# A change to a kernel

A Trainium2 kernel in raw Bass. Each change is traced through the code before it is run; then its result is given, and at the end why.

## The inputs

From the reference program:

~~~python
D_MODEL = 1024
BATCH = 1
SEQ = 2048
DEPTH = 2
DEC_BATCH = 1
DEC_SEQ = 64
PAST_LEN = 1024
CHUNK = 64
Q_BLOCK = 128
EPS = 1e-6
ROPE_BASE = 10000.0
MLA_HEADS = 8
QK_NOPE = 64
QK_ROPE = 32
V_HEAD = 64
Q_LORA = 384
KV_LORA = 256
M_HEADS = 4
M_DK = 64
M_DV = 128
G_HEADS = 8
G_DK = 128
G_DV = 128
CONV_W = 4
MIX_A = MLA_HEADS * V_HEAD + M_HEADS * M_DV
MIX_C = G_HEADS * G_DV
G_CONV_CH = 2 * G_HEADS * G_DK + G_HEADS * G_DV
IN_A_SIZES = (Q_LORA, KV_LORA, QK_ROPE, M_HEADS * M_DK, M_HEADS * M_DK, M_HEADS * M_DV,
              M_HEADS, M_HEADS, M_HEADS * M_DV, MIX_A)
IN_C_SIZES = (G_CONV_CH, G_HEADS, G_HEADS, MIX_C)
IN_A_DIM = sum(IN_A_SIZES)
IN_C_DIM = sum(IN_C_SIZES)
kernel_name = 'hybrid_mla_mlstm_gdn_stream_step'
~~~

The reference program's inputs, by name, type and shape:

~~~text
x_prompt: float32 [1, 2048, 1024]
x_sample: float32 [1, 64, 1024]
c_prompt: float32 [1, 1024]
c_sample: float32 [1, 1024]
cache_kv_latent: float32 [1, 1024, 256]
cache_k_rope: float32 [1, 1024, 32]
state_mlstm_C: float32 [1, 4, 64, 128]
state_mlstm_n: float32 [1, 4, 64]
state_mlstm_m: float32 [1, 4]
state_gdn_S: float32 [1, 8, 128, 128]
state_gdn_conv: float32 [1, 3, 3072]
a_w_ada: float32 [1024, 3072]
a_b_ada: float32 [3072]
a_g_norm: float32 [1024]
a_w_in: float32 [1024, 3240]
a_g_q_a: float32 [384]
a_w_q_b: float32 [384, 8, 96]
a_g_kv_a: float32 [256]
a_w_kv_b: float32 [256, 8, 128]
a_b_i: float32 [4]
a_b_f: float32 [4]
a_g_out: float32 [4, 128]
a_w_out: float32 [1024, 1024]
c_w_ada: float32 [1024, 3072]
c_b_ada: float32 [3072]
c_g_norm: float32 [1024]
c_w_in: float32 [1024, 4112]
c_w_conv: float32 [4, 3072]
c_a_log: float32 [8]
c_dt_bias: float32 [8]
c_g_out: float32 [128]
c_w_out: float32 [1024, 1024]
g_final: float32 [1024]
~~~

## The kernel

This version passes the check below. Parts that the changes do not touch are left out, as marked.

~~~python
from contextlib import ExitStack
import concourse.bass as bass
from concourse import mybir
F32 = mybir.dt.float32
ALU = mybir.AluOpType
ACT = mybir.ActivationFunctionType
AXX = mybir.AxisListType.X
P = 128
D = 1024
SEQ = 2048
DEC = 64
PAST = 1024
KD = D // P
NT = SEQ // P
NP = PAST // P
TS = NT
EPS = 1e-6
H, DN, DR, DV = 8, 64, 32, 64
DQ = DN + DR
# ... lines 20 to 23 left out
C_Q, C_KV, C_G, C_MQ, C_MV, C_MO, C_Z, W_A = 0, 384, 672, 680, 1192, 1704, 2216, 3240
D_MQ, D_G = 672, 1696
# ... lines 26 to 28 left out
CONST_NAMES = ["ident", "upto", "after", "neg", "diag", "ones"]
BATCHES = [[4 * k + j for j in range(4)] for k in range(NT // 4)] + [[TS]]
SOLVED = 2
def rows(t):
    return DEC if isinstance(t, int) and t == TS else P
class Chain:
    def __init__(self, eng, sem, per_round=0):
        self.eng, self.sem, self.n, self.base, self.k = eng, sem, per_round, 0, 0
# ... lines 37 to 39 left out
    def link(self, ins):
        self.k += 1
        ins.then_inc(self.sem, 1)
        self.eng.wait_ge(self.sem, self.base + self.k)
# ... lines 44 to 53 left out
class Modulation:
    def __init__(self, nc, ctx, K, pre, ps):
# ... lines 56 to 59 left out
        self.ps = ps
        self.ps_row = ctx.enter_context(nc.psum_tensor(pre + "ps_row", [P, 512], F32))
        self.w_in = [nc.alloc_semaphore(f"{pre}wada_in{j}") for j in range(2)]
        self.row_done, self.row_out, self.turned, self.own = (
            nc.alloc_semaphore(pre + n) for n in ("row_done", "row_out", "mod_turned", "mod_own"))
# ... lines 65 to 67 left out
    def rows(self, pe, j):
        nc = self.nc
        pe.wait_ge(self.w_in[j], 16)
        for k in range(KD):
            for q in (2 * j, 2 * j + 1):
                mm = nc.tensor.matmul(self.ps_row[32 * q:32 * q + 2, :], self.K["silu_c"][:, k:16:KD],
                                      self.w[j][:, k, q % 2 * 512:(q % 2 + 1) * 512],
                                      start=(k == 0), stop=(k == KD - 1))
        mm.then_inc(self.row_done, 1)
    def turn(self, pe):
        nc = self.nc
        pe.wait_ge(self.row_out, 4)
        for b in range(16):
            mm = nc.tensor.transpose(self.ps[:, 2 * b:2 * b + 2], self.row[:, b * P:(b + 1) * P],
                                     self.K["consts"][0:2, 0, 0:2])
        mm.then_inc(self.turned, 1)
# ... lines 84 to 88 left out
        nc, K, ch, mt = self.nc, self.K, Chain(dve, self.own), self.mt
# ... lines 90 to 96 left out
class Past:
    def __init__(self, nc, ctx, K):
        self.nc, self.K = nc, K
        def sb(name, shape):
            return ctx.enter_context(nc.sbuf_tensor("b_" + name, shape, F32))
# ... lines 102 to 106 left out
        self.kT = sb("kT", [DQ, H, PAST])
        self.v = sb("v", [P, NP, H * DV])
        self.pst, self.psv, self.psk = (
            [ctx.enter_context(nc.psum_tensor(f"b_ps{i}{u}", [P, 512], F32)) for u in range(2)] for i in range(3))
        (self.w_in, self.c_in, self.turned, self.turned_out, self.v_done, self.v_out, self.k_done, self.k_out,
         self.st_v, self.st_k, self.own) = (nc.alloc_semaphore("b_" + n) for n in (
# ... lines 113 to 125 left out
    def turn(self, pe, t):
        nc, ident, pst = self.nc, self.K["consts"][:, 0, :], self.pst[t % 2]
        if t == 0:
            pe.wait_ge(self.c_in, 32)
        if t >= 2:
            pe.wait_ge(self.k_out, t - 1)
        for k in range(2):
            nc.tensor.transpose(pst[:, k * P:(k + 1) * P], self.c[:, t, k * P:(k + 1) * P], ident)
        nc.tensor.transpose(pst[:DR, 256:256 + P], self.kr[:, t, :], ident).then_inc(self.turned, 1)
# ... lines 135 to 156 left out
    def turned_to(self, dve, t):
        nc, pst = self.nc, self.pst[t % 2]
# ... lines 159 to 162 left out
    def vector(self, dve, t):
        nc, kT, psk = self.nc, self.kT, self.psk[t % 2]
# ... lines 165 to 174 left out
def setup(nc, io, sc, K):
    with ExitStack() as ctx:
        def sb(name, shape):
            return ctx.enter_context(nc.sbuf_tensor(name, shape, F32))
# ... lines 179 to 191 left out
        def _(sp):
            sp.dma_start(K["cs"][:, :, :], io["cos_sin"].rearrange("p (t c) -> p t c", c=DR)).then_inc(consts_in, 16)
            sp.dma_start(K["consts"][:, :, :], io["consts"].rearrange("p (c n) -> p c n", n=P)).then_inc(consts_in, 16)
            at = 0
# ... lines 196 to 233 left out
        def _(pe):
            ident = K["consts"][:, 0, :]
# ... lines 236 to 284 left out
        for dst, c0 in ((wk, 0), (wv, DN)):
            sp.dma_start(dst[:, k, :].rearrange("p (h d) -> p h d", d=DN),
                         w[k * P:(k + 1) * P, :, c0:c0 + DN]).then_inc(loaded, 16)
def project_a(nc, io, sc, K):
    with ExitStack() as ctx:
        def sb(name, shape):
            return ctx.enter_context(nc.sbuf_tensor("a_" + name, shape, F32))
        def sem(name):
            return nc.alloc_semaphore("a_" + name)
# ... lines 294 to 310 left out
        qT = sb("qT", [DQ, H, P])
        kT = sb("kT", [DQ, H, P])
# ... lines 313 to 319 left out
        pst = [ctx.enter_context(nc.psum_tensor(f"a_pst{i}", [P, 4, P], F32)) for i in range(2)]
        psp = [ctx.enter_context(nc.psum_tensor(f"a_psp{i}", [P, 512], F32)) for i in range(2)]
        bank = [ctx.enter_context(nc.psum_tensor(f"a_bank{i}", [P, 512], F32)) for i in range(4)]
# ... lines 323 to 341 left out
        ident = K["consts"][:, 0, :]
        block = ctx.enter_context(nc.Block())
        @block.sync
        def _(sp):
            names = list(PARTS)
            for name, (c0, c1) in PARTS.items():
# ... lines 348 to 352 left out
                s0 = D_MQ if name == "mlstm" else c0
# ... lines 354 to 411 left out
        def _(pe):
# ... lines 413 to 424 left out
            def proj(t, u, name, c0, w):
                n = rows(t)
                o, done = claim(name, t)
                weights, at = (w_lat, c0) if c0 < C_MQ else (w_in, c0 - C_MQ)
# ... lines 429 to 436 left out
            def body(t, u, i, nxt):
# ... lines 438 to 485 left out
                nc.tensor.transpose(psp[1][:DR, 256:256 + n], qf[:n, H, DN:], ident[:n, :n]).then_inc(krT_done, 1)
# ... lines 487 to 496 left out
        def _(act):
            ch = Chain(act, act_own, 1)
            def square_x(t, u, i):
# ... lines 500 to 502 left out
                nc.scalar.activation(junk[:n, :], x[u][:n, :], ACT.Square, scale=float(D) ** -0.5,
                                     accum_out=xs[:n, 0:1]).then_inc(x_squared, 1)
                act.wait_ge(x_squared, t + 1)
            def turned_x(t, u):
                n = rows(t)
                s = PROMPT if n == P else SAMPLE
                for k in range(KD):
                    if k % 4 == 0:
                        act.wait_ge(xT_done, 2 * t + 1 + k // 4)
                    ins = nc.scalar.activation(hT[u][:, k, :n], pst[k // 4][:, k % 4, :n], ACT.Identity,
                                               bias=K["shift"][:, 0, k, s:s + 1], scale=K["scale"][:, 0, k, s:s + 1])
# ... lines 514 to 521 left out
            def body(t, u, i, nxt):
# ... lines 523 to 549 left out
                for half in range(2):
                    o, free = take(f"q{half}", t)
                    nc.scalar.activation(qf[:n, half * 4:half * 4 + 4, :],
                                         o[:n, 0:384].rearrange("p (h d) -> p h d", d=DQ), ACT.Copy,
                                         scale=float(DQ) ** -0.5).then_inc(free, 1)
# ... lines 555 to 569 left out
                act.dma_start(sc["qT"][:, :, bass.ds(t * P, n)], qT[:, :, :n]).then_inc(st_q, 16)
                act.wait_ge(kT_out, t + 1)
                act.dma_start(sc["kT"][:, :, bass.ds(t * P, n)], kT[:, :, :n]).then_inc(st_k, 16)
            tile_rounds(act, body)
        @block.vector
        def _(dve):
            ch = Chain(dve, dve_own, 14)
            def scale_x(t, u):
                n = rows(t)
                dve.wait_ge(x_squared, t + 1)
                nc.vector.tensor_scalar(xs[:n, 1:2], xs[:n, 0:1], EPS, None, ALU.add).then_inc(x_mean, 1)
# ... lines 581 to 589 left out
            def body(t, u, i, nxt):
# ... lines 591 to 603 left out
                nc.vector.tensor_scalar(ls[:n, 2:4], ls[:n, 0:2], EPS, None, ALU.add).then_inc(lat_mean, 1)
# ... lines 605 to 639 left out
                nc.vector.tensor_tensor(x2, rt[:n, 2], rt[:n, 3], ALU.add).then_inc(roped, 1)
                o, free = take("kT", t)
# ... lines 642 to 644 left out
                ch.link(nc.vector.tensor_copy(kT[0:DN, 0:H:2, :n], o[0:DN]))
                nc.vector.tensor_copy(kT[0:DN, 1:H:2, :n], o[DN:P]).then_inc(free, 1)
                dve.wait_ge(z_tanh, 2 * (t + 1))
                ch.link(nc.vector.tensor_scalar(tz[:n, 2, :], tz[:n, 2, :], 1.0, 0.5, ALU.add, ALU.mult))
# ... lines 649 to 654 left out
                nc.vector.tensor_copy(kT[DN:DQ, :, :n],
                                      psp[1][:DR, 256:256 + n].unsqueeze(1).broadcast_to([DR, H, n])).then_inc(kT_out, 1)
                if n == P:
                    o, free = take("ada", t)
                    dve.wait_ge(ada_in[u], 64 * (i + 1))
                    for g in range(2):
                        ins = nc.vector.tensor_tensor(b_ada[u][:, g * P:(g + 1) * P], o[32 * g:32 * g + 2, 0:P],
                                                      b_ada[u][:, g * P:(g + 1) * P], ALU.add)
                    ins.then_inc(free, 1)
            tile_rounds(dve, body)
def attend(nc, io, sc, K):
    with ExitStack() as ctx:
        def sb(name, shape):
# ... lines 668 to 682 stand in the diff
        o_sb = [sb(f"o{u}", [P, 512]) for u in range(2)]
# ... lines 684 to 697 stand in the diff
            sem(n) for n in ("o_full", "oT_out", "o_back", "o_out", "den_own"))
        stored = [sem(f"stored{u}") for u in range(2)]
        (m_init, m_init_in, m_qkv_in, m_abs, m_log, m_lf, m_sums, m_sums_out, m_w, m_wr, m_wr_out, m_pm, m_pend, m_pend_out,
         m_pmT, m_M, m_args, m_Mr, m_Mr_out) = (
            sem(n) for n in ("m_init", "m_init_in", "m_qkv_in", "m_abs", "m_log", "m_lf", "m_sums", "m_sums_out", "m_w", "m_wr",
                             "m_wr_out", "m_pm", "m_pend", "m_pend_out", "m_pmT", "m_M", "m_args", "m_Mr", "m_Mr_out"))
        lf, lt, cum, tot, w, M, prev, mend, pend, ex, wr, pm, Mr, zr, low, zero, negI = (
# ... lines 705 to 749 stand in the diff
        def _(sp):
            def load_q(k):
# ... lines 752 to 784 stand in the diff
        @block.gpsimd
        def _(pool):
# ... lines 787 to 792 stand in the diff
            put(prev[:, 0, :], 0.0, 4)
            put(K["m_C0"][:, :, :], 0.0, 5)
            for u in range(M_RING):
                put(K[f"m_vx{u}"][:, :, MV:], 1.0, 6 + u)
            with nc.allow_non_contiguous_dma(reason="normalisers, 256 values"):
                pool.dma_start(prev[:, TS, :], io["state_mlstm_m"].rearrange("a h -> (a h)").partition_broadcast(P)).then_inc(m_init_in, 16)
                for b in range(2):
                    half = slice(b * MK, (b + 1) * MK)
                    pool.dma_start(K["m_C1"][half, :, 0:MV], io["state_mlstm_C"].rearrange("(a b) k v -> b k a v", b=2)[b]).then_inc(m_init_in, 16)
                    pool.dma_start(K["m_C1"][half, :, MV:], io["state_mlstm_n"].rearrange("(a b) k -> b k a", b=2)[b].unsqueeze(2)).then_inc(m_init_in, 16)
            for k, t in enumerate(order):
                n = rows(t)
                if k >= 2:
                    pool.wait_ge(o_out, k - 1)
                pool.dma_start(gt[k % 2][:n, :], sc["ym"][t * P:t * P + n, S_G:S_G + 512]).then_inc(gt_in[k % 2], 16)
                if k >= 1:
                    m = rows(order[k - 1])
                    r = order[k - 1] * P
                    pool.wait_ge(o_out, k)
                    pool.dma_start(sc["mix"][r:r + m, 0:512], o_sb[(k - 1) % 2][:m, :]).then_inc(stored[(k - 1) % 2], 16)
            pool.wait_ge(o_out, NT + 1)
            pool.dma_start(sc["mix"][SEQ - P:SEQ, 0:512], o_sb[NT % 2][:, :]).then_inc(stored[NT % 2], 16)
            for u in range(2):
                pool.wait_ge(stored[u], 16 * ((NT + 2 - u) // 2))
            pool.wait_ge(m_init_in, 80)
# ... lines 818 to 856 stand in the diff
                        elif t % 4 == 0:
# ... lines 858 to 864 stand in the diff
                for j in js:
                    w = width(t, j)
# ... lines 867 to 875 stand in the diff
                pe.wait_ge(oT_out, k + 1)
                for pair in range(4):
                    mm = nc.tensor.transpose(pso[k % 2][:n, pair, :], oT[:, pair, :n], ident)
                mm.then_inc(o_back, 1)
            def gates(s):
                if s == 16:
                    pe.wait_ge(m_lf, 1)
                    nc.tensor.matmul(free_a[:, 0:COLS], upto, flat(lf), start=True, stop=True)
                    nc.tensor.matmul(free_a[:, 128:128 + COLS], ones, flat(lf), start=True, stop=True).then_inc(m_sums, 1)
                if s == 20:
                    pe.wait_ge(m_w, 1)
                    nc.tensor.transpose(free_b[0:COLS, 0:P], flat(w), ident).then_inc(m_wr, 1)
                if s == 24:
                    pe.wait_ge(m_pm, 1)
                    pe.wait_ge(m_sums_out, 1)
# ... lines 891 to 935 stand in the diff
                return nc.scalar.activation(out, src, ACT.Copy)
            def gates(s):
                if s == 12:
                    act.wait_ge(m_abs, 1)
                    nc.scalar.activation(lt[:, :, :], lt[:, :, :], ACT.Exp, scale=-1.0).then_inc(m_log, 1)
                    act.wait_ge(m_log, 1)
                    nc.scalar.activation(lt[:, :, :], lt[:, :, :], ACT.Ln, bias=1.0).then_inc(m_log, 1)
                if s == 30:
                    act.wait_ge(m_args, 1)
# ... lines 945 to 971 stand in the diff
                        act.wait_ge(o_back, k)
                    nc.scalar.activation(oT[:, :, :n], pso[k % 2][:, :, :n], ACT.Copy).then_inc(oT_out, 1)
        @block.vector
        def _(dve):
            ch = Chain(dve, den_own)
            f, li = K["mif"][:, :, MH:], K["mif"][:, :, 0:MH]
            def gates(s):
                if s == 10:
                    nc.vector.scalar_tensor_tensor(lt[:, :, :], f, -1.0, f, ALU.mult, ALU.max).then_inc(m_abs, 1)
                    ch.link(nc.vector.tensor_scalar(lf[:, :, :], f, 0.0, None, ALU.min))
                    ch.link(nc.vector.tensor_scalar(negI[:, :], ident[0:COLS, 0:COLS], -1.0, None, ALU.mult))
                if s == 14:
                    dve.wait_ge(m_log, 2)
                    ch.link(nc.vector.tensor_tensor(lf[:, :, :], lf[:, :, :], lt[:, :, :], ALU.subtract))
                    nc.vector.memset(lf[DEC:P, TS, :], 0.0).then_inc(m_lf, 1)
                if s == 18:
                    dve.wait_ge(m_sums, 1)
                    ch.link(nc.vector.tensor_copy(flat(cum), free_a[:, 0:COLS]))
                    nc.vector.tensor_copy(flat(tot), free_a[:, 128:128 + COLS]).then_inc(m_sums_out, 1)
                    ch.link(nc.vector.tensor_tensor(w[:, :, :], li, cum[:, :, :], ALU.subtract))
                    nc.vector.memset(w[DEC:P, TS, :], -1e30).then_inc(m_w, 1)
                if s == 22:
                    dve.wait_ge(m_wr, 1)
                    nc.vector.tensor_copy(wr[:, :], free_b[0:COLS, 0:P]).then_inc(m_wr_out, 1)
                    dve.wait_ge(m_wr_out, 1)
                    dve.wait_ge(m_init, 5 + M_RING)
                    nc.vector.tensor_tensor_scan(pm[:, :], zr[:, :], wr[:, :], low[:, :], ALU.add, ALU.max).then_inc(m_pm, 1)
                if s == 26:
                    dve.wait_ge(m_pend, 1)
                    nc.vector.tensor_copy(flat(pend), free_a[:, 0:COLS]).then_inc(m_pend_out, 1)
                    dve.wait_ge(m_pend_out, 1)
                    dve.wait_ge(m_sums_out, 1)
                    ch.link(nc.vector.tensor_tensor(lt[:, :, :], pend[:, :, :], tot[:, :, :], ALU.add))
                    for h in range(MH):
                        ch.link(nc.vector.tensor_tensor_scan(mend[:, 0:NT, h], tot[:, 0:NT, h], lt[:, 0:NT, h], zero[:, :],
                                                             ALU.add, ALU.max))
                    ch.link(nc.vector.tensor_copy(prev[:, 1:NT, :], mend[:, 0:NT - 1, :]))
                    dve.wait_ge(m_init_in, 80)
                    ch.link(nc.vector.tensor_tensor(mend[:, TS, :], prev[:, TS, :], tot[:, TS, :], ALU.add))
                    ch.link(nc.vector.tensor_tensor(mend[:, TS, :], mend[:, TS, :], lt[:, TS, :], ALU.max))
                    dve.wait_ge(m_pmT, 1)
                    nc.vector.tensor_tensor(flat(M), free_b[:, 0:COLS], flat(prev), ALU.max).then_inc(m_M, 1)
# ... lines 1014 to 1018 left out
                    nc.vector.scalar_tensor_tensor(ex[:, :, 12:16], M[:, :, :], -1.0, cum[:, :, :], ALU.mult,
                                                   ALU.subtract).then_inc(m_args, 1)
                if s == 30:
                    dve.wait_ge(m_Mr, 1)
                    nc.vector.tensor_copy(Mr[:, :], free_a[0:COLS, 0:P]).then_inc(m_Mr_out, 1)
# ... lines 1024 to 1060 stand in the diff
                    ch.link(nc.vector.tensor_tensor(o_sb[u][:n, :].rearrange("p (h d) -> p h d", d=DV),
                                                    pso[u][:n, :, :].rearrange("p a (b d) -> p (a b) d", d=DV),
                                                    den[:n, u, :].unsqueeze(2).broadcast_to([n, H, DV]), ALU.mult))
                    dve.wait_ge(gt_in[u], 16 * (k // 2 + 1))
                    nc.vector.tensor_tensor(o_sb[u][:n, :], o_sb[u][:n, :], gt[u][:n, :], ALU.mult).then_inc(o_out, 1)
def mlstm(nc, io, sc, K):
    with ExitStack() as ctx:
        def sb(name, shape):
            return ctx.enter_context(nc.sbuf_tensor("m_" + name, shape, F32))
        def sem(name):
            return nc.alloc_semaphore("m_" + name)
        TILES = NT + 1
        COLS = TILES * MH
# ... lines 1074 to 1082 left out
        qT, kT, qwT = (sb(n, [P, MH // 2, P]) for n in ("qT", "kT", "qwT"))
# ... lines 1084 to 1090 left out
        bank = [ctx.enter_context(nc.psum_tensor(f"m_bank{i}", [P, 512], F32)) for i in range(8)]
# ... lines 1092 to 1100 left out
        ident, negm = (K["consts"][:, CONST_NAMES.index(n), :] for n in ("ident", "neg"))
        BANK = {"num0": 0, "qwT": 0, "num1": 1, "mixT0": 1, "C": 2, "qk1": 3, "y0": 4, "turn": 5, "y1": 5, "D": 6, "mixT1": 6,
                "qk0": 7}
        order = [(n, 0) for n in ("turn", "qk0", "qk1", "D")] + [("turn", 1), ("qwT", 0)]
# ... lines 1105 to 1134 left out
        def place(h):
# ... lines 1136 to 1188 left out
        def _(pe):
# ... lines 1190 to 1207 left out
            def scores(t):
                n = rows(t)
                banks = [claim(pe, f"qk{b}", t) for b in range(2)]
# ... lines 1211 to 1242 left out
            def numerators(t):
# ... lines 1244 to 1246 left out
                banks = [claim(pe, f"num{b}", t) for b in range(2)]
# ... lines 1248 to 1297 left out
        def _(act):
            def turned(t):
# ... lines 1300 to 1304 left out
                nc.scalar.activation(kT[:, :, :n], by_head(o[:, 2 * P:], n), ACT.Copy, scale=MK ** -0.5).then_inc(free, 1)
# ... lines 1306 to 1429 left out
def project_c(nc, io, sc, K):
    with ExitStack() as ctx:
        def sb(name, shape):
            return ctx.enter_context(nc.sbuf_tensor("d_" + name, shape, F32))
        def sem(name):
            return nc.alloc_semaphore("d_" + name)
# ... lines 1436 to 1438 left out
        THIRDS = [(0, 352), (352, 696), (696, AB + D)]
# ... lines 1440 to 1455 left out
        pst = [ctx.enter_context(nc.psum_tensor(f"d_pst{i}", [P, 4, P], F32)) for i in range(2)]
        bank = [ctx.enter_context(nc.psum_tensor(f"d_bank{i}", [P, 512], F32)) for i in range(3)]
# ... lines 1458 to 1461 left out
        turned = [sem(f"turned{b}") for b in range(2)]
        turned_out = [sem(f"turned_out{b}") for b in range(2)]
# ... lines 1464 to 1474 left out
        ident = K["consts"][:, 0, :]
# ... lines 1476 to 1486 left out
        def put_block(r, b):
            turn = Item("turn", r, b)
# ... lines 1489 to 1519 left out
        blocks = [w for w in work if w.kind == "block"]
# ... lines 1521 to 1525 left out
        def gate_columns(w):
            c0, c1 = THIRDS[w.b]
# ... lines 1528 to 1607 left out
        def _(pe):
# ... lines 1609 to 1611 left out
            for w in work:
# ... lines 1613 to 1634 left out
                elif w.kind == "z":
                    c0, c1 = THIRDS[w.b]
# ... lines 1637 to 1657 left out
        def _(act):
            last = len(parts) - 1
            def load_w(*which):
                for j in which:
                    c0, c1 = parts[j]
# ... lines 1663 to 1668 left out
            for w in work:
                n = w.n
                if w.kind == "norm":
# ... lines 1672 to 1678 left out
                    nc.scalar.activation(xn[w.k % 2][:n, :], x[w.k % AHEAD][:n, :], ACT.Square, scale=float(D) ** -0.5,
                                         accum_out=xs[:n, 0:1]).then_inc(x_squared, 1)
# ... lines 1681 to 1781 left out
class Solver:
# ... lines 1783 to 1786 left out
        def sb(name, shape):
            return ctx.enter_context(nc.sbuf_tensor(pre + name, shape, F32))
# ... lines 1789 to 1797 left out
    def tiles(self, k):
# ... lines 1799 to 1814 left out
    def turn(self, act, k):
        n, s = 32 * len(self.batches[k]), self.SQ
        act.wait_ge(self.T_ready, k + 1)
        if k >= 1:
            act.wait_ge(self.st_TT, 16 * k)
        self.nc.scalar.activation(self.TT[:n, :].rearrange("p (s i) -> p s i", i=s),
                                  self.T[k % self.bufs][:n, 0:1024].rearrange("p (i s) -> p s i", s=s), ACT.Copy).then_inc(self.TT_ready, 1)
    def begin(self, dve):
        self.ch = Chain(dve, self.own)
# ... lines 1824 to 1826 left out
    def at(self, a, n, r0, c0, rows_, cols_):
        return a[:n, 0:1024].rearrange("p (s i) -> p s i", i=self.SQ)[:, r0:r0 + rows_, c0:c0 + cols_]
# ... lines 1829 to 1881 left out
def local(nc, io, sc, K):
    with ExitStack() as ctx:
        def sb(name, shape):
            return ctx.enter_context(nc.sbuf_tensor("l_" + name, shape, F32))
        def sem(name):
            return nc.alloc_semaphore("l_" + name)
# ... lines 1888 to 1890 left out
        kT, qT = ([sb(f"{n}{v}", [P, GH, P]) for v in range(LOADS)] for n in ("kT", "qT"))
# ... lines 1892 to 1899 left out
        bank = [ctx.enter_context(nc.psum_tensor(f"l_bank{i}", [P, 512], F32)) for i in range(8)]
        filled = [sem(f"filled{b}") for b in range(8)]
        freed = [sem(f"freed{b}") for b in range(8)]
        par_d, par_a, own, decayed, masked, squared, next_in, cleared = (
            sem(n) for n in ("par_d", "par_a", "own", "decayed", "masked", "squared", "next_in", "cleared"))
        kT_in, qT_in = ([sem(f"{n}_in{v}") for v in range(LOADS)] for n in ("kT", "qT"))
# ... lines 1906 to 1908 left out
        order = [("sums", 0)]
# ... lines 1910 to 2030 left out
        def _(act):
# ... lines 2032 to 2045 left out
            def decays(t):
                m = M[t % 2]
                for c in GR:
# ... lines 2049 to 2052 left out
                    for h in range(4):
                        ins = nc.scalar.activation(m[:, 4 * c + h, :], o[:, h * P:(h + 1) * P], ACT.Relu, scale=-1.0,
                                                   bias=Gc[:, t, 4 * c + h:4 * c + h + 1])
# ... lines 2056 to 2126 left out
def recur(nc, io, sc, K):
    with ExitStack() as ctx:
        def sb(name, shape):
            return ctx.enter_context(nc.sbuf_tensor("r_" + name, shape, F32))
        def sem(name):
            return nc.alloc_semaphore("r_" + name)
# ... lines 2133 to 2135 left out
        qT, aT, z = ([sb(f"{n}{u}", [P, GH, P]) for u in range(2)] for n in ("qT", "aT", "z"))
        kT, TT, Tc, nA = K["n_kT"], K["n_TT"], K["n_Tc"], K["n_nA"]
# ... lines 2138 to 2152 left out
        bank = [ctx.enter_context(nc.psum_tensor(f"r_bank{i}", [P, 512], F32)) for i in range(8)]
# ... lines 2154 to 2156 left out
            [sem(f"{n}_in{u}") for u in range(2)] for n in ("kT", "qT", "lv", "aT", "kv", "z", "x"))
# ... lines 2158 to 2162 left out
        ident = K["consts"][:, 0, :]
# ... lines 2164 to 2168 left out
        order = [(n, 0) for n in LEVELS]
# ... lines 2170 to 2592 left out
        sc = {"ym": scratch("ym", (T, S_W)), "v": scratch("v", (T, H * DV)), "kT": scratch("kT", (DQ, H, T)),
              "qT": scratch("qT", (DQ, H, T)), "pv": scratch("pv", (PAST, H * DV)),
              "pkT": scratch("pkT", (DQ, H, PAST)), "x1": scratch("x1", (T, D)),
              "mix": scratch("mix", (T, D)), "qkv": scratch("qkv", (SEQ + P, GC)), "z": scratch("z", (T, D)), "gate": scratch("gate", (2, D)), "ada": scratch("ada", (2, 3 * D)),
              "g_T": scratch("g_T", ((NT + 1) * 32, 1024)), "g_TTd": scratch("g_TTd", ((NT + 1) * 32, 1024))}
# ... lines 2598 to 2666 left out
~~~

## The check

Each version is built for the chip and then run in the instruction-level simulator with its race detector on. The run must end, and the outputs must be finite and agree with the reference within bounds. A version can fail by a data race, a semaphore race, a deadlock, NaN or inf, wrong values, a read of memory that it has not written, or a refusal by the build. The simulator fills memory that was never written with NaN and refuses most reads of bytes that still belong to an earlier tile.

## Change 1, to the kernel above

~~~diff
--- before.py
+++ after.py
@@ -668,15 +668,15 @@
             return ctx.enter_context(nc.sbuf_tensor("c_" + name, shape, F32))
         def sem(name):
             return nc.alloc_semaphore("c_" + name)
-        HALF = 8
-        kT = sb("kT", [DQ, H, SEQ + DEC])
+        MASKED = DQ + 1
+        kT = sb("kT", [MASKED, H, SEQ + DEC])
         v = sb("v", [P, NT + 1, H * DV])
-        q = [sb(f"q{u}", [DQ, H, P]) for u in range(2)]
-        prob = [sb(f"prob{u}", [P, SEQ]) for u in range(2)]
+        q = [sb(f"q{u}", [MASKED, H, P]) for u in range(2)]
+        prob = [sb(f"prob{u}", [P, SEQ]) for u in range(3)]
         probT = [sb(f"probT{u}", [P, NT, P]) for u in range(4)]
-        part = sb("part", [P, 2, 2])
-        negmax = sb("negmax", [P, 2])
-        sums = [sb(f"sums{u}", [P, H, 2]) for u in range(2)]
+        part = sb("part", [P, 4, 2])
+        negmax = sb("negmax", [P, 4])
+        sums = [sb(f"sums{u}", [P, H, 2]) for u in range(3)]
         den = sb("den", [P, 2, H])
         gt = [sb(f"gt{u}", [P, 512]) for u in range(2)]
         oT = sb("oT", [P, 4, P])
@@ -684,14 +684,15 @@
         ps = ctx.enter_context(nc.psum_tensor("c_ps", [P, SEQ], F32))
         pst = [ctx.enter_context(nc.psum_tensor(f"c_pst{i}", [P, 4, P], F32)) for i in range(2)]
         pso = [ctx.enter_context(nc.psum_tensor(f"c_pso{i}", [P, 4, P], F32)) for i in range(2)]
-        s_keys_in = [sem(f"s_keys_in{h}") for h in range(H)]
+        s_keys_in = [sem(f"s_keys_in{h}") for h in range(2)]
+        first_keys_in, q_set, mask_set = (sem(n) for n in ("first_keys_in", "q_set", "mask_set"))
         s_vals_in = sem("s_vals_in")
         keys_in = [sem(f"keys_in{g}") for g in range(4)]
         vals_in = [sem(f"vals_in{g}") for g in range(4)]
         q_in = [sem(f"q_in{u}") for u in range(2)]
         gt_in = [sem(f"gt_in{u}") for u in range(2)]
-        scored, expd, part_max, row_max, masked = (
-            sem(n) for n in ("scored", "expd", "part_max", "row_max", "masked"))
+        scored, expd, part_max, row_max = (
+            sem(n) for n in ("scored", "expd", "part_max", "row_max"))
         turned = sem("turned")
         turned_out = [sem(f"turned_out{b}") for b in range(2)]
         o_full, oT_out, o_back, o_out, den_own = (
@@ -705,45 +706,70 @@
             K["m_" + n] for n in ("lf", "lt", "cum", "tot", "w", "M", "prev", "mend", "pend", "ex", "wr", "pm", "Mr", "zr",
                                   "low", "zero", "negI"))
         COLS = (NT + 1) * MH
-        free_a, free_b = ps[:, 512:1024], ps[:, 1536:2048]
+        free_a, free_b = ps[:, 1536:1792], ps[:, 1792:2048]
         upto, ones = (K["consts"][:, CONST_NAMES.index(n), :] for n in ("upto", "ones"))
         def flat(a):
             return a[:, :, :].rearrange("p t h -> p (t h)")
-        order = [TS] + list(range(NT))
-        N = H * len(order)
+        order = [0, 1, 2, 3, TS] + list(range(4, NT))
         keys = {t: (PAST + DEC if t == TS else (t + 1) * P) for t in order}
         tiles = {t: -(-keys[t] // P) for t in order}
-        pieces = {t: 2 if tiles[t] > HALF else 1 for t in order}
+        chunks = {t: -(-tiles[t] // 4) for t in order}
+        pieces = {t: 2 if chunks[t] > 2 else 1 for t in order}
         groups = {t: -(-tiles[t] // 4) for t in order}
         col0 = {t: PAST if t == TS else 0 for t in order}
         def at(t):
             return order.index(t)
-        def head(s):
-            return order[s // H], s % H
-        piece_no, group_no, place, before_at, mask_no, parts_no = {}, {}, {}, {}, {}, {}
-        last_at, n_mask, n_part = {}, 0, 0
+        units = [(t, (2 * h, 2 * h + 1) if t == TS else (h,)) for t in order for h in range(H // 2 if t == TS else H)]
+        N = len(units)
+        first_unit = {t: min(s for s in range(N) if units[s][0] == t) for t in order}
+        last_unit = {t: max(s for s in range(N) if units[s][0] == t) for t in order}
+        piece_no, group_no, parts_no, banks, before_bank = {}, {}, {}, {}, {}
+        last_in, n_part, nxt = [0] * 4, 0, 0
         for s in range(N):
-            t, h = head(s)
-            for i in range(pieces[t]):
+            t = units[s][0]
+            m = chunks[t]
+            if m in (2, 4) and nxt % 2:
+                nxt = (nxt + 1) % 4
+            if m == 1 and nxt == 3:
+                nxt = 0
+            mine = [(nxt + c) % 4 for c in range(m)]
+            nxt = (nxt + m) % 4
+            split = [mine] if pieces[t] == 1 else [mine[:2], mine[2:]] if mine[0] < 3 else [mine[:1], mine[1:]]
+            for i, some in enumerate(split):
                 piece_no[s, i] = len(piece_no) + 1
-                place[s, i] = i if pieces[t] == 2 else s % 2
-                before_at[s, i] = last_at.get(place[s, i], 0)
-                last_at[place[s, i]] = piece_no[s, i]
+                banks[s, i] = some
+                for b in some:
+                    before_bank[s, b] = last_in[b]
+                    last_in[b] = piece_no[s, i]
             for g in range(groups[t]):
                 group_no[s, g] = len(group_no) + 1
-            n_mask += t != TS
             n_part += 2 if pieces[t] == 2 else 0
-            mask_no[s], parts_no[s] = n_mask, n_part
+            parts_no[s] = n_part
+        def span(s, i):
+            t = units[s][0]
+            c0 = 512 * sum(len(banks[s, x]) for x in range(i))
+            return c0, min(c0 + 512 * len(banks[s, i]), keys[t]), 512 * banks[s, i][0]
         def all_exp(s):
-            return piece_no[s, pieces[head(s)[0]] - 1]
+            return piece_no[s, pieces[units[s][0]] - 1]
         def last_group(s):
-            return group_no[s, groups[head(s)[0]] - 1]
+            return group_no[s, groups[units[s][0]] - 1]
         def copies(s, b):
-            t, h = head(s)
-            return [g for g in range(groups[t]) if group_no[s, g] % 2 == b]
+            return [g for g in range(groups[units[s][0]]) if group_no[s, g] % 2 == b]
         def width(t, j):
             return min(P, keys[t] - j * P)
-        STEPS = range(N + 5)
+        work_at = {}
+        for t in order:
+            for p in range(H // 2):
+                s0 = first_unit[t] + (p if t == TS else 2 * p)
+                both = (s0, s0) if t == TS else (s0, s0 + 1)
+                js, m = list(range(tiles[t])), (tiles[t] + 1) // 2
+                if t == TS:
+                    work_at.setdefault(both[1] + 3, []).append((t, p, both, js))
+                else:
+                    work_at.setdefault(both[1] + 3, []).append((t, p, both, js[:m]))
+                    if js[m:]:
+                        work_at.setdefault(both[1] + 4, []).append((t, p, both, js[m:]))
+        STEPS = range(N + 7)
         ident, diag = K["consts"][:, 0, :], K["consts"][:, 4, :]
         block = ctx.enter_context(nc.Block())
         @block.sync
@@ -752,33 +778,33 @@
                 t = order[k]
                 n = rows(t)
                 if k >= 2:
-                    sp.wait_ge(scored, piece_no[(k - 1) * H - 1, pieces[order[k - 2]] - 1])
-                sp.dma_start(q[k % 2][:, :, :n], sc["qT"][:, :, t * P:t * P + n]).then_inc(q_in[k % 2], 16)
-            def load_s_keys(h):
-                sp.dma_start(kT[:, h, PAST:2 * PAST], sc["pkT"][:, h, :]).then_inc(s_keys_in[h], 16)
-                sp.dma_start(kT[:, h, 2 * PAST:], sc["kT"][:, h, SEQ:SEQ + DEC]).then_inc(s_keys_in[h], 16)
+                    sp.wait_ge(scored, all_exp(last_unit[order[k - 2]]))
+                sp.dma_start(q[k % 2][0:DQ, :, :n], sc["qT"][:, :, t * P:t * P + n]).then_inc(q_in[k % 2], 16)
+            def load_s_keys(c):
+                hs = slice(4 * c, 4 * c + 4)
+                sp.dma_start(kT[0:DQ, hs, PAST:2 * PAST], sc["pkT"][:, hs, :]).then_inc(s_keys_in[c], 16)
+                sp.dma_start(kT[0:DQ, hs, 2 * PAST:], sc["kT"][:, hs, SEQ:SEQ + DEC]).then_inc(s_keys_in[c], 16)
             def load_group(g):
-                sp.dma_start(kT[:, :, g * 512:(g + 1) * 512],
-                             sc["kT"][:, :, g * 512:(g + 1) * 512]).then_inc(keys_in[g], 16)
+                for hs, got in ((slice(0, 2), first_keys_in), (slice(2, H), keys_in[0])) if g == 0 else ((slice(0, H), keys_in[g]),):
+                    sp.dma_start(kT[0:DQ, hs, g * 512:(g + 1) * 512],
+                                 sc["kT"][:, hs, g * 512:(g + 1) * 512]).then_inc(got, 16)
                 sp.dma_start(v[:, 4 * g:4 * g + 4, :], sc["v"][g * 512:(g + 1) * 512, :].rearrange(
                     "(t p) n -> p t n", p=P)).then_inc(vals_in[g], 16)
             load_q(0)
+            load_group(0)
+            load_q(1)
             load_s_keys(0)
             load_s_keys(1)
             sp.dma_start(v[:, NP:2 * NP, :], sc["pv"].rearrange("(t p) n -> p t n", p=P)).then_inc(s_vals_in, 16)
             sp.dma_start(v[:DEC, 2 * NP, :], sc["v"][SEQ:SEQ + DEC, :]).then_inc(s_vals_in, 16)
-            for h in range(2, H):
-                load_s_keys(h)
-            load_q(1)
-            load_group(0)
             load_group(1)
             for k in range(2, len(order)):
                 load_q(k)
-                if k == 2:
-                    sp.wait_ge(o_full, 1)
+                if k == 6:
+                    sp.wait_ge(o_full, 5)
                     load_group(2)
                     load_group(3)
-                if k == 6:
+                if k == 8:
                     for j in range(M_RING):
                         load_qkv(sp, sc, K, j, m_qkv_in)
             sp.wait_ge(m_qkv_in, 32 * M_RING)
@@ -787,6 +813,13 @@
             def put(a, value, k):
                 nc.gpsimd.memset(a, value).then_inc(m_init, 1)
                 pool.wait_ge(m_init, k)
+            for u in range(2):
+                nc.gpsimd.memset(q[u][DQ:MASKED, :, 0:64], 1.0).then_inc(q_set, 1)
+                nc.gpsimd.memset(q[u][DQ:MASKED, :, 64:P], 0.0).then_inc(q_set, 1)
+            blocks = kT[DQ:MASKED, :, 0:SEQ].rearrange("p h (b n) -> p h b n", n=P)
+            for b in range(4):
+                nc.gpsimd.memset(blocks[:, :, 4 * b:4 * b + 4, 0:64], 0.0).then_inc(mask_set, 1)
+                nc.gpsimd.memset(blocks[:, :, 4 * b:4 * b + 4, 64:P], -1e30).then_inc(mask_set, 1)
             put(zr[:, :], 0.0, 1)
             put(low[:, :], -1e30, 2)
             put(zero[:, :], 0.0, 3)
@@ -818,39 +851,53 @@
         @block.tensor
         def _(pe):
             def scores(s):
-                t, h = head(s)
-                n, k = rows(t), at(t)
+                t, hs = units[s]
+                n, k, h = rows(t), at(t), hs[0]
                 if t == TS:
-                    pe.wait_ge(s_keys_in[h], 32)
+                    pe.wait_ge(s_keys_in[h // 4], 32)
+                elif s == 0:
+                    pe.wait_ge(q_set, 4)
+                    pe.wait_ge(mask_set, 2)
+                    pe.wait_ge(first_keys_in, 16)
+                elif s == 2:
+                    pe.wait_ge(keys_in[0], 16)
                 elif h == 0 and t % 4 == 0:
                     pe.wait_ge(keys_in[t // 4], 16)
+                    pe.wait_ge(mask_set, 2 * (t // 4 + 1))
                 if h == 0:
                     pe.wait_ge(q_in[k % 2], 16 * (k // 2 + 1))
                 for i in range(pieces[t]):
-                    if before_at[s, i]:
-                        pe.wait_ge(expd, before_at[s, i])
-                    c0, c1 = i * HALF * P, min((i + 1) * HALF * P, keys[t])
-                    for a in range(c0, c1, 512):
+                    c0, c1, o = span(s, i)
+                    for j, bank in enumerate(banks[s, i]):
+                        if before_bank[s, bank]:
+                            pe.wait_ge(expd, before_bank[s, bank])
+                        a = c0 + 512 * j
                         b = min(a + 512, c1)
-                        o = place[s, i] * HALF * P + a - c0
-                        mm = nc.tensor.matmul(ps[:n, o:o + b - a], q[k % 2][:, h, :n],
-                                              kT[:, h, col0[t] + a:col0[t] + b], start=True, stop=True)
+                        o = 512 * bank
+                        if t == TS:
+                            for u in range(2):
+                                mm = nc.tensor.matmul(ps[64 * u:64 * u + 64, o:o + b - a], q[k % 2][0:DQ, hs[u], :n],
+                                                      kT[0:DQ, hs[u], col0[t] + a:col0[t] + b], start=True, stop=True)
+                            continue
+                        e = b - P if b == keys[t] else b
+                        if e > a:
+                            mm = nc.tensor.matmul(ps[:, o:o + e - a], q[k % 2][0:DQ, h, :], kT[0:DQ, h, a:e], start=True, stop=True)
+                        if b > e:
+                            mm = nc.tensor.matmul(ps[:, o + e - a:o + b - a], q[k % 2][:, h, :], kT[:, h, e:b], start=True, stop=True)
                     mm.then_inc(scored, 1)
             def turn(s, g):
-                t, h = head(s)
-                n, c = rows(t), group_no[s, g]
+                t, c = units[s][0], group_no[s, g]
                 if g == 0:
                     pe.wait_ge(expd, all_exp(s))
                 if c > 2:
                     pe.wait_ge(turned_out[c % 2], (c - 1) // 2)
                 for j in range(4 * g, min(4 * g + 4, tiles[t])):
                     w = width(t, j)
-                    mm = nc.tensor.transpose(pst[c % 2][:w, j % 4, :n], prob[s % 2][:n, j * P:j * P + w], ident[:n, :n])
+                    mm = nc.tensor.transpose(pst[c % 2][:w, j % 4, :], prob[s % 3][:, j * P:j * P + w], ident)
                 mm.then_inc(turned, 1)
-            def values(p, js):
-                t, h0 = head(2 * p)
-                n, k = rows(t), at(t)
-                if js and js[0] == 0:
+            def values(t, p, both, js):
+                n, k, h0 = rows(t), at(t), 2 * p
+                if js[0] == 0:
                     if h0 == 0:
                         if t == TS:
                             pe.wait_ge(s_vals_in, 32)
@@ -858,7 +905,7 @@
                             pe.wait_ge(vals_in[t // 4], 16)
                         if k >= 2:
                             pe.wait_ge(o_out, k - 1)
-                    c = last_group(2 * p + 1)
+                    c = last_group(both[1])
                     pe.wait_ge(turned_out[c % 2], (c + 1) // 2)
                     if c > 1:
                         pe.wait_ge(turned_out[(c - 1) % 2], c // 2)
@@ -867,9 +914,9 @@
                     for u in range(2):
                         mm = nc.tensor.matmul(pso[k % 2][u * DV:(u + 1) * DV, h0 // 2, :n],
                                               v[:w, col0[t] // P + j, (h0 + u) * DV:(h0 + u + 1) * DV],
-                                              probT[(2 * p + u) % 4][:w, j, :n],
+                                              probT[both[u] % 4][:w, j, u * 64:u * 64 + 64] if t == TS else probT[both[u] % 4][:, j, :],
                                               start=(j == 0), stop=(j == tiles[t] - 1))
-                if js and js[-1] == tiles[t] - 1 and h0 == H - 2:
+                if js[-1] == tiles[t] - 1 and h0 == H - 2:
                     mm.then_inc(o_full, 1)
             def turn_back(k):
                 n = rows(order[k])
@@ -891,45 +938,35 @@
                     nc.tensor.matmul(free_a[:, 0:COLS], pm[:, P - 1:P].broadcast_to([COLS, P]), ident[0:COLS, 0:COLS],
                                      start=True, stop=True).then_inc(m_pend, 1)
                     pe.wait_ge(m_wr_out, 1)
+                    pe.wait_ge(m_pend_out, 1)
                     nc.tensor.transpose(free_b[:, 0:COLS], pm[:, :], ident[0:COLS, 0:COLS]).then_inc(m_pmT, 1)
                 if s == 28:
                     pe.wait_ge(m_M, 1)
                     pe.wait_ge(m_pend_out, 1)
                     nc.tensor.transpose(free_a[0:COLS, 0:P], flat(M), ident).then_inc(m_Mr, 1)
-                if s == 40:
+                if s == first_unit[TS]:
                     pe.wait_ge(m_Mr_out, 1)
             for s in STEPS:
                 gates(s)
                 if s < N:
                     scores(s)
-                k = (s - 12) // H
-                if s >= 12 and s == H * k + 12:
-                    turn_back(k)
-                e, p, half = s - 1, (s - 1) // 2 - 1, (s - 1) % 2
-                js = []
-                if 0 <= p < N // 2:
-                    m = tiles[head(2 * p)[0]]
-                    js = list(range(m))[(m + 1) // 2:] if half else list(range(m))[:(m + 1) // 2]
-                if 0 <= e < N:
-                    n_g = groups[head(e)[0]]
-                    for g in range(min(2, n_g)):
-                        turn(e, g)
-                    if js:
-                        values(p, js)
-                    for g in range(2, n_g):
-                        turn(e, g)
-                elif js:
-                    values(p, js)
+                for k, t in enumerate(order):
+                    if s == last_unit[t] + 6:
+                        turn_back(k)
+                e = s - 2
+                n_g = groups[units[e][0]] if 0 <= e < N else 0
+                for g in range(min(2, n_g)):
+                    turn(e, g)
+                for item in work_at.get(s, []):
+                    values(*item)
+                for g in range(2, n_g):
+                    turn(e, g)
         def copy_turned(eng, copy, s, g):
-            t, h = head(s)
-            n, c = rows(t), group_no[s, g]
+            t, c = units[s][0], group_no[s, g]
             m = min(4, tiles[t] - 4 * g)
             eng.wait_ge(turned, c)
             w = width(t, 4 * g + m - 1)
-            if w == P:
-                copy(probT[s % 4][:, 4 * g:4 * g + m, :n], pst[c % 2][:, 0:m, :n]).then_inc(turned_out[c % 2], 1)
-            else:
-                copy(probT[s % 4][:w, 4 * g:4 * g + m, :n], pst[c % 2][:w, 0:m, :n]).then_inc(turned_out[c % 2], 1)
+            copy(probT[s % 4][:w, 4 * g:4 * g + m, :], pst[c % 2][:w, 0:m, :]).then_inc(turned_out[c % 2], 1)
         @block.scalar
         def _(act):
             def copy(out, src):
@@ -945,27 +982,28 @@
                     nc.scalar.activation(ex[:, :, :], ex[:, :, :], ACT.Exp)
             for s in STEPS:
                 gates(s)
-                mine = copies(s - 1, 1) if 1 <= s <= N else []
+                mine = copies(s - 2, 1) if 2 <= s < N + 2 else []
                 if mine and mine[0] < 2:
-                    copy_turned(act, copy, s - 1, mine[0])
-                for i in range(2):
-                    if s < N and i < pieces[head(s)[0]]:
-                        t, h = head(s)
-                        n = rows(t)
-                        if i == 0:
-                            act.wait_ge(row_max, s + 1)
-                            if s >= 2:
-                                act.wait_ge(turned, last_group(s - 2))
-                        c0, c1 = i * HALF * P, min((i + 1) * HALF * P, keys[t])
-                        o = place[s, i] * HALF * P
-                        nc.scalar.activation(prob[s % 2][:n, c0:c1], ps[:n, o:o + c1 - c0], ACT.Exp,
-                                             bias=negmax[:n, s % 2:s % 2 + 1],
-                                             accum_out=sums[at(t) % 2][:n, h, i:i + 1]).then_inc(expd, 1)
+                    copy_turned(act, copy, s - 2, mine[0])
+                if s < N:
+                    t, hs = units[s]
+                    act.wait_ge(row_max, s + 1)
+                    if s >= 3:
+                        act.wait_ge(turned, last_group(s - 3))
+                    if s == first_unit[t] and at(t) >= 3:
+                        act.wait_ge(o_out, at(t) - 2)
+                    for i in range(pieces[t]):
+                        c0, c1, o = span(s, i)
+                        h = hs[0] // len(hs)
+                        nc.scalar.activation(prob[s % 3][:, c0:c1], ps[:, o:o + c1 - c0], ACT.Exp,
+                                             bias=negmax[:, s % 4:s % 4 + 1],
+                                             accum_out=sums[at(t) % 3][:, h, i:i + 1]).then_inc(expd, 1)
                 for g in mine:
                     if g >= 2:
-                        copy_turned(act, copy, s - 1, g)
-                k = (s - 11) // H
-                if s >= 11 and s == H * k + 11:
+                        copy_turned(act, copy, s - 2, g)
+                for k, t in enumerate(order):
+                    if s != last_unit[t] + 5:
+                        continue
                     n = rows(order[k])
                     act.wait_ge(o_full, k + 1)
                     if k >= 1:
@@ -1024,37 +1062,35 @@
             for s in STEPS:
                 gates(s)
                 if s < N:
-                    t, h = head(s)
-                    n = rows(t)
+                    t, u4 = units[s][0], s % 4
                     for i in range(pieces[t]):
                         dve.wait_ge(scored, piece_no[s, i])
-                        c0, c1 = i * HALF * P, min((i + 1) * HALF * P, keys[t])
-                        o = place[s, i] * HALF * P
-                        if t != TS and i == pieces[t] - 1:
-                            d = o + c1 - c0 - P
-                            nc.vector.tensor_tensor(ps[:, d:d + P], ps[:, d:d + P], diag, ALU.add).then_inc(masked, 1)
-                            dve.wait_ge(masked, mask_no[s])
+                        c0, c1, o = span(s, i)
                         if pieces[t] == 1:
-                            nc.vector.tensor_reduce(negmax[:n, s % 2:s % 2 + 1], ps[:n, o:o + c1 - c0], AXX, ALU.max,
+                            nc.vector.tensor_reduce(negmax[:, u4:u4 + 1], ps[:, o:o + c1 - c0], AXX, ALU.max,
                                                     negate=True).then_inc(row_max, 1)
                         else:
-                            nc.vector.tensor_reduce(part[:n, s % 2, i:i + 1], ps[:n, o:o + c1 - c0], AXX,
+                            nc.vector.tensor_reduce(part[:, u4, i:i + 1], ps[:, o:o + c1 - c0], AXX,
                                                     ALU.max).then_inc(part_max, 1)
                     if pieces[t] == 2:
                         dve.wait_ge(part_max, parts_no[s])
-                        nc.vector.tensor_reduce(negmax[:n, s % 2:s % 2 + 1], part[:n, s % 2, :], AXX, ALU.max,
+                        nc.vector.tensor_reduce(negmax[:, u4:u4 + 1], part[:, u4, :], AXX, ALU.max,
                                                 negate=True).then_inc(row_max, 1)
-                if 1 <= s <= N:
-                    for g in copies(s - 1, 0):
-                        copy_turned(dve, nc.vector.tensor_copy, s - 1, g)
-                k = (s - 12) // H
-                if s >= 12 and s == H * k + 12:
-                    t, u = order[k], k % 2
-                    n = rows(t)
+                if 2 <= s < N + 2:
+                    for g in copies(s - 2, 0):
+                        copy_turned(dve, nc.vector.tensor_copy, s - 2, g)
+                for k, t in enumerate(order):
+                    if s != last_unit[t] + 6:
+                        continue
+                    u, total = k % 2, sums[k % 3]
+                    n, m = rows(t), last_unit[t] - first_unit[t] + 1
                     if pieces[t] == 2:
-                        ch.link(nc.vector.tensor_tensor(sums[u][:n, :, 0], sums[u][:n, :, 0], sums[u][:n, :, 1],
-                                                        ALU.add))
-                    ch.link(nc.vector.reciprocal(den[:n, u, :], sums[u][:n, :, 0]))
+                        ch.link(nc.vector.tensor_tensor(total[:, 0:m, 0], total[:, 0:m, 0], total[:, 0:m, 1], ALU.add))
+                    if t == TS:
+                        for b in range(2):
+                            ch.link(nc.vector.reciprocal(den[0:64, u, b:H:2], total[64 * b:64 * b + 64, 0:m, 0]))
+                    else:
+                        ch.link(nc.vector.reciprocal(den[:, u, :], total[:, :, 0]))
                     if k >= 2:
                         dve.wait_ge(stored[u], 16 * (k // 2))
                     dve.wait_ge(o_back, k + 1)
~~~

### Trace

1. Hunks in order.
 - `kT` and `q` grow to 97 partitions. `prob` and `sums` go to 3 copies, and `part` and `negmax` to 4 columns.
 - Key semaphores are regrouped: `s_keys_in` (2), `first_keys_in`, `q_set`, `mask_set`. `masked` is removed.
 - `free_a` and `free_b` move to `ps[:, 1536:1792]` and `ps[:, 1792:2048]`.
 - `order` puts TS fifth. Units, banks, `span` and `work_at` are new.
 - SP loads are reordered. Pool memsets row 96 of `q` and `kT`.
 - PE `scores`, `turn` and `values` are rewritten, `gates` gains `pe.wait_ge(m_pend_out, 1)`, and the `s == 40` gate moves to `first_unit[TS]`.
 - The ACT exp, DVE reductions, denominators and turned copies are re-indexed, with lag 2 instead of 1.

2. Bank table. Tiles 0 to 3 have 1 chunk and 8 units each, s = 0..31.
 - `if m == 1 and nxt == 3: nxt = 0` keeps them in banks 0, 1, 2. Unit 31 takes bank 1, so nxt = 2.
 - TS has 1088 keys, 9 tiles, 3 chunks and 2 pieces. Units 32..35 take [2,3]+[0], [1,2]+[3], [0,1]+[2], [3]+[0,1].
 - Unit 36 (tile 4, 2 chunks) takes [2,3].
 - No piece wraps from bank 3 to bank 0, so each `ps[:, o:o + c1 - c0]` is contiguous. For 4 chunks starting at 2 the split is [2,3],[0,1], also contiguous.

3. Reuse of a bank. PE waits `expd >= before_bank[s, bank]`. The exp of that piece comes after `act.wait_ge(row_max, s + 1)`, so both DVE and ACT have finished reading. Unit 3 in bank 0 waits for `expd` 1, which is unit 0's piece. That is ordered.

4. Does the rank-one mask replace the `diag` add?
 - Row 96 of `q` is 1 for columns 0:64 and 0 for the rest. Row 96 of `kT` is 0 for the first 64 keys of each block and -1e30 for the last 64.
 - The product masks queries 0..63 against keys 64..127, a mask by chunks of 64, which fits `CHUNK = 64` and the unmasked 64-token sample. The contents of `diag` are left out.
 - Unit 0 has a=0, b=128, e=0, so only the 97-row matmul runs. Tile 3 has e=384, and both matmuls use `start=True` on disjoint columns of a bank with no accumulation, so the cleared bits do no harm.

5. Who writes row 96 first? Pool issues 4 memsets on `q_set` and 8 on `mask_set`. Unit 0 waits for 4 and 2. Later groups wait for `2 * (t // 4 + 1)`. The DMAs write only `0:DQ`, so the row survives. Partition 96 is the start of a quadrant.

6. SP. `load_q(k)` waits for `scored` at the last piece of order[k-2].
 - `first_keys_in` carries one DMA (16), `keys_in[0]` one (16), and each `s_keys_in` two (32). Each wait is for the full count.
 - Groups 2 and 3 overwrite the TS keys and values only after `o_full` 5, which is TS itself (k=4). Its values run at PE step 38, while q of k=7 is first needed at step 52. That wait can be met.

7. TS matmuls write `ps[64*u:64*u + 64, ...]`, so both halves of the 128 partitions are filled before the 128-partition reduce and exp. `probT[...][:w, j, u * 64:u * 64 + 64]` picks the matching head. The last tile has w=64, and only 64 partitions are copied and read.

8. Rings. `prob[s % 3]`: exp of s waits for `turned` of s-3. `negmax` has 4 columns, and DVE at s is held back by `scored`, whose bank reuse needs the earlier exps. `sums` with k % 3 is guarded by `o_out >= at(t) - 2`. For k=3 that is `o_out` 1, so the sums of k=0 have been read.

9. Gates. `free_a` and `free_b` now share bank 3, where before they sat in banks 1 and 3. The Trainium skill's PSUM page says that engines must be kept apart by bank and quadrant, not by address. So each PE write here has to be ordered against every DVE read of either half.
 - s=16: PE writes the sums. DVE copies `cum` and `tot` at s=18.
 - s=20: PE waits for `m_w` 1, which comes from an instruction DVE issues after both copies. The vector queue is strict FIFO and `ch.link` on `w` waits in between.
 - s=24: the `free_a` matmul follows `m_pm` and `m_sums_out`, after the read of `wr`. The transpose into `free_b` would meet the DVE read of `pend` from `free_a`. The new `pe.wait_ge(m_pend_out, 1)` orders those two.

10. Can that new wait be met? Its only producer among the printed lines is in the DVE `gates`, under `if s == 26`: `nc.vector.tensor_copy(flat(pend), free_a[:, 0:COLS]).then_inc(m_pend_out, 1)`. The new wait stands in the PE `gates` under `if s == 24`, and the PE loop runs `gates(s)` before `scores(s)`.
 - PE on reaching step 24 has issued scores 0..23, each with one piece. `scored` can be at most 24.
 - DVE at step 24 has no gate. It then runs `dve.wait_ge(scored, piece_no[s, i])` with `piece_no[24, 0]` = 25.
 - That increment comes from the matmul of unit 24, which PE issues only after `gates(24)` returns.
 - DVE must pass that wait, and `scored` 26 at step 25, before `gates(26)` sets `m_pend_out`.
 - The cycle is PE: `m_pend_out` 1 needs DVE step 26, and DVE: `scored` 25 needs PE past gate 24.

11. Is there a way out? `m_pend` itself is incremented before the wait, but DVE looks at it only at step 26, in one in-order stream. The DVE gates at s=22 and s=26 are unchanged by the diff. ACT has nothing that increments either semaphore; it stops at `row_max` 25. Before the change PE went on to scores 24, 25 and 26, which let DVE arrive at step 26. The later wait on `m_pend_out` at s=28 was harmless for that reason: DVE needs only `scored` 26 to reach its gate. The new wait is two steps too early.

12. Remaining places. The `s == 32` gate waits for `m_Mr_out`, set by DVE at s=30, which needs `scored` 30, issued by then. ACT's lag-2 copies and PE's `turned_out` waits follow `group_no` parity. For SBUF, `prob` adds 8 KiB per partition; the total cannot be formed, since the sizes in K are left out.

13. Weighing. The riskiest layout change, two gate regions in bank 3, is ordered by the added wait, but that wait closes a cycle between PE and DVE at step 24 on every schedule. No data race, unwritten read or wrong value was found ahead of it. The forecast is a deadlock in `attend`, with PE on `m_pend_out` >= 1 and DVE on `scored` >= 25.

Verdict before the run: it deadlocks (chance of passing: 3 in 100).

### Result

The version deadlocked.

~~~text
DeadlockException: Deadlock detected!
simulate(): machine quiescent with 12 timeline(s) still parked — deadlock:
  Core 0: PE waits for DVE, DVE waits for PE.
  The program has branches, so an instruction said to be still to come may never run.
  Core 0: PE is stuck at I-3200 (Matmult, kernel.py:942): c_m_pend_out (Sem145) is 0 and must be >= 1. DVE I-7750 (TensorCopy, kernel.py:1039) would add 1, but comes 3 instructions after I-7744, where DVE is stuck.
  Core 0: DVE is stuck at I-7744 (TensorReduce, kernel.py:1070): c_scored (Sem118) is 24 and must be >= 25. PE I-3204 (Matmult, kernel.py:886) would add 1, but comes 3 instructions after I-3200, where PE is stuck; 175 more instructions would add to it.
  Core 0: SP is stuck at I-2829 (DMACopy, kernel.py:782): c_scored (Sem118) is 24 and must be >= 32. PE I-3204 (Matmult, kernel.py:886) would add 1, but comes 3 instructions af
~~~

## Trying a fix

Step 10 found this cycle: PE at `c_m_pend_out` 0 of 1, DVE at `c_scored` 24 of 25; SP's 32 only follows (message cut). The `free_b` transpose must keep its wait but stand after scores 24 and 25, hence PE gate 26, before DVE needs `m_pmT`.

~~~diff
--- before.py
+++ after.py
@@ -938,4 +938,5 @@
                     nc.tensor.matmul(free_a[:, 0:COLS], pm[:, P - 1:P].broadcast_to([COLS, P]), ident[0:COLS, 0:COLS],
                                      start=True, stop=True).then_inc(m_pend, 1)
+                if s == 26:
                     pe.wait_ge(m_wr_out, 1)
                     pe.wait_ge(m_pend_out, 1)
~~~

At gate 26 PE has issued 26 scores and turned unit 23, all that DVE needs to finish step 25 and copy `pend`. DVE then waits for `m_pmT`, which PE's next instruction supplies. The order in bank 3 stays as intended, and gate 28 still follows `m_M`. The main risk is a fault after step 24 that the deadlock hid, in the sample's units or the longer tiles; the ring and bank counts rechecked there hold, so a pass is likely. Chance of passing: 85 in 100.

The patched version passed the check.

The run confirms that the deadlock is gone and that the check finds no second fault behind it; the patched version was not run on a chip. The patch cures the cycle and keeps the order that the change wanted in bank 3. With it, the transpose into `free_b` follows scores 25, and PE holds scores 26 back until `pend` is copied. The moved wait on `m_wr_out` adds nothing, since gate 24's `m_pm` already implies it. The words "must keep its wait" above are too strict: placed at gate 24 ahead of the matmul that raises `m_pend`, the transpose would need no wait on `m_pend_out`, because DVE's own wait for `m_pend` would put it before the read of `pend`.

## Why change 1 failed

The deciding rule comes from the order of the code: a wait may not stand, in its own stream, ahead of an instruction that its producer needs first.

Before the change `free_a` and `free_b` lay in banks 1 and 3, so the transpose needed no wait for the read of `pend`, and the wait at gate 28 came late enough.

A chip would hang too: both waits sit in in-order streams and can never be met.

The trace in hindsight. The forecast was right, and step 10 decided it. Step 9 correctly found what the added wait was for, and "two steps too early" in step 11 agrees with the patched version, which has the wait at gate 26 and passed.

Three details of step 11 are false. ACT does not get as far as `row_max` 25: at step 24 it first runs `copy_turned` for unit 22, whose group number is 23, and waits for `turned` 23, which PE issues only after `gates(24)`. And "DVE needs only `scored` 26 to reach its gate" leaves out `turned` 24, for the copy of unit 23 at step 25; PE supplies it in its own step 25. Both counts belong to the changed version, while that sentence of step 11 speaks of the kernel before the change: there the sample's eight units came first, with two pieces and three groups each, so DVE needed `scored` 34 and `turned` 40 to reach its gate. None of the three changes the verdict.

Step 4 left the contents of `diag` open, and step 12 the SBUF total. The patched version passed with the mask and the buffers unchanged, which settles for the check that the new mask gives right values and that the buffers fit.

To carry over. When a change adds a wait to a loop that staggers work over several engines, find the step at which the producer signals and count what that engine must first receive from the waiting one. Where a shared PSUM bank is the reason for the wait, check whether issuing the signalling write last already gives the order.
